# A change to a kernel

A Trainium2 kernel in raw Bass. Each change is traced through the code before it is run; then its result is given, and at the end why.

## The inputs

From the reference program:

~~~python
D_MODEL = 1024
BATCH = 1
SEQ = 1024
DEPTH = 2
GRID_W = 64
CTX_LEN = 256
N_EVEN = (DEPTH + 1) // 2
N_ODD = DEPTH // 2
D_FF = -(-(8 * D_MODEL) // (3 * 256)) * 256
NORM_EPS = 1e-6
D_HY = D_MODEL // 2
HY_ORDER = 2
HY_SHORT = 3
HY_EMB = 33
HY_BANDS = (HY_EMB - 1) // 2
HY_FILTER_ORDER = 64
HY_FAST_DECAY = 0.3
HY_SLOW_DECAY = 1.5
HY_TARGET = 1e-2
MLA_HEADS = 8
MLA_NOPE = 64
MLA_ROPE = 32
MLA_V = 64
MLA_Q_RANK = 384
MLA_KV_RANK = 256
MLA_SCALE = (MLA_NOPE + MLA_ROPE) ** -0.5
ROPE_AXIS = MLA_ROPE // 2
ROPE_BASE = 10000.0
Q_BLOCK = 128
EVEN_IN = (HY_ORDER + 1) * D_HY + MLA_Q_RANK + MLA_KV_RANK + MLA_ROPE
EVEN_MIX = D_HY + MLA_HEADS * MLA_V
D_RNN = 1280
RG_BLOCKS = 10
RG_BW = D_RNN // RG_BLOCKS
RG_CONV = 4
RG_C = 8.0
kernel_name = 'hybrid_hyena_mla_rglru_flow_block'
~~~

The reference program's inputs, by name, type and shape:

~~~text
x: float32 [1, 1024, 1024]
c: float32 [1, 1024]
ctx: float32 [1, 256, 1024]
c_ctx: float32 [1024]
ada_w: float32 [2, 1024, 6144]
ada_b: float32 [2, 6144]
norm1_g: float32 [2, 1024]
norm2_g: float32 [2, 1024]
ffn_w_in: float32 [2, 1024, 5632]
ffn_w_out: float32 [2, 2816, 1024]
ev_w_in: float32 [1, 1024, 2208]
hy_short_w: float32 [1, 3, 1536]
hy_short_b: float32 [1, 1536]
hy_w1: float32 [1, 33, 64]
hy_b1: float32 [1, 64]
hy_w2: float32 [1, 64, 64]
hy_b2: float32 [1, 64]
hy_w3: float32 [1, 64, 1024]
hy_freq: float32 [1, 64]
hy_bias: float32 [1, 2, 512]
mla_q_norm_g: float32 [1, 384]
mla_w_uq: float32 [1, 384, 768]
mla_kv_norm_g: float32 [1, 256]
mla_w_ukv: float32 [1, 256, 1024]
mla_qk_g_q: float32 [1, 96]
mla_qk_g_k: float32 [1, 96]
ev_w_out: float32 [1, 1024, 1024]
rg_w_in: float32 [1, 1024, 2560]
rg_conv_w: float32 [1, 4, 1280]
rg_conv_b: float32 [1, 1280]
rg_w_a: float32 [1, 2, 10, 128, 128]
rg_b_a: float32 [1, 2, 1280]
rg_w_x: float32 [1, 2, 10, 128, 128]
rg_b_x: float32 [1, 2, 1280]
rg_lambda: float32 [1, 2, 1280]
rg_w_out: float32 [1, 1280, 1024]
~~~

## The kernel

This version passes the check below. Parts that the changes do not touch are left out, as marked.

~~~python
import math
from contextlib import ExitStack, contextmanager
import numpy as np
import concourse.bass as bass
from concourse import mybir
F32 = mybir.dt.float32
F32R = mybir.dt.float32r
ACT = mybir.ActivationFunctionType
ALU = mybir.AluOpType
AX_X = mybir.AxisListType.X
P = 128
D = 1024
KT = D // P
LAT, CTX = 1024, 256
T = LAT + CTX
NT = T // P
# ... lines 17 to 23 left out
Q_RANK, KV_RANK, ROPE = 384, 256, 32
NOPE, VD, HEADS = 64, 64, 8
QD = NOPE + ROPE
LT = (Q_RANK + KV_RANK) // P
MLA_SCALE = QD ** -0.5
D_RNN = 1280
RT = D_RNN // P
HID_F = 64
EMB = 33
GRID_W = 64
BANK = 512
CHUNKS = {T: [(0, 512), (512, 512), (1024, 256)], LAT: [(0, 512), (512, 512)]}
N_LAT, R_LAT, M_LAT = 1536, 12, 8
N_CTX, R_CTX, M_CTX = 384, 3, 2
ORDER_LAT = [0, 6, 1, 2, 3, 4, 5]
ORDER_CTX = [0, 4]
# ... lines 40 to 52 left out
SS0 = 2000
WS = KT * P
W0 = SS0 + T
S0 = W0 + 2 * WS
X0 = S0 + 4 * WS
H0 = X0 + KT * T
R0 = H0 + 2 * KT * T
END = (229368 - BASE) // 32 * 8
ATT0 = END - 4 * T
CONSTS = {}
_at = C0
for _name, _len in (("ident", P), ("ones", P), ("mods", 2 * 96), ("coef", 4 * 32), ("gains", 4 * KT), ("ada_b", 2 * 48),
                    ("hy_w", 12 * 3), ("hy_b", 12), ("hy_bias", 8), ("mlp", 3), ("cc", 16), ("silu_c", 16),
                    ("g_lat", 5), ("rg_w", 40), ("rg_b", 10), ("rg_ba", 40), ("rg_lam", 20), ("rg_sp", 80),
# ... lines 67 to 73 stand in the diff
FFN_PAIRS = GROUPS * 3
PHASES = [Phase("ev_in", 9, 9), Phase("ev_out", 4, 4), Phase("ffn0", FFN_PAIRS, GROUPS * 6),
          Phase("rg_in", RT, 3 * RT), Phase("rg_out", KT, KT // 2), Phase("ffn1", FFN_PAIRS, GROUPS * 6)]
PH = {}
_w = _a = 0
for _p in PHASES:
# ... lines 80 to 84 left out
class Steps:
    def __init__(self, eng, sem):
        self.eng, self.sem, self.n, self.extra = eng, sem, 0, 0
# ... lines 88 to 96 left out
        before = self.n
# ... lines 98 to 102 left out
class Kernel:
    def __init__(self, nc, ctx, dram):
        self.nc, self.ctx, self.d, self.placed = nc, ctx, dram, {}
        self.bank = ctx.enter_context(nc.psum_tensor("bank", [P, 8, BANK], F32))
        self.acc = [self.bank[:, 3 * s:3 * s + 3, :].rearrange("p b n -> p (b n)") for s in range(2)]
        self.w = [self.at(f"w_raw{s}", W0 + s * WS, [P, WS]) for s in range(2)]
        self.w_hi = [self.at(f"w_hi{s}", S0 + 2 * s * WS, [P, WS], F32R) for s in range(2)]
        self.w_lo = [self.at(f"w_lo{s}", S0 + (2 * s + 1) * WS, [P, WS], F32R) for s in range(2)]
        self.x = self.at("x", X0, [P, KT, T])
        self.h_hi = self.at("h_hi", H0, [P, KT, T], F32R)
        self.h_lo = self.at("h_lo", H0 + KT * T, [P, KT, T], F32R)
        self.ss = self.at("ss", SS0, [P, T])
        self.c = c = {name: self.at("c_" + name, at, [P, n]) for name, (at, n) in CONSTS.items()}
        self.ident, self.ones, self.mods, self.coef = c["ident"], c["ones"], c["mods"], c["coef"]
        self.gains, self.ada_b, self.cc, self.silu_c = c["gains"], c["ada_b"], c["cc"], c["silu_c"]
        self.hy_w, self.hy_b, self.hy_bias, self.mlp = c["hy_w"], c["hy_b"], c["hy_bias"], c["mlp"]
        self.g_lat, self.stat, self.rstd = c["g_lat"], c["stat"], c["rstd"]
        self.rg_w, self.rg_b, self.rg_ba = c["rg_w"], c["rg_b"], c["rg_ba"]
        self.rg_lam, self.rg_sp = c["rg_lam"], c["rg_sp"]
        self.w_full = [self.sem(f"weights_landed{s}") for s in range(2)]
        self.split_hi = [self.sem(f"weights_hi{s}") for s in range(2)]
        self.split_lo = [self.sem(f"weights_lo{s}") for s in range(2)]
        self.half_done, self.hi_ready, self.h_mid = self.sem("half_done"), self.sem("hi_ready"), self.sem("h_mid")
        self.acc_full = [self.sem(f"sums_ready{s}") for s in range(2)]
        self.acc_free = [self.sem(f"sums_read{s}") for s in range(2)]
        self.stat_full, self.ms_ready, self.sd_ready = self.sem("stat_full"), self.sem("ms_ready"), self.sem("sd_ready")
        self.diag_ready, self.bc_full, self.rr_ready = self.sem("diag_ready"), self.sem("bc_full"), self.sem("rr_ready")
        self.xr_ready, self.h_ready = self.sem("xr_ready"), self.sem("h_ready")
        self.x_new, self.sq_ready, self.ss_done = self.sem("x_new"), self.sem("sq_ready"), self.sem("ss_done")
        self.sqs = 0
    def at(self, name, word, shape, dt=F32):
        key = (word, tuple(shape), str(dt))
        if key not in self.placed:
            self.placed[key] = self.nc.alloc_sbuf_tensor_at(name, shape, dt, offset=BASE + 4 * word)
        return self.placed[key]
    def sem(self, name):
        return self.ctx.enter_context(self.nc.semaphore(name))
# ... lines 140 to 151 left out
def split_hi(k, e, s, pair, sem, count):
    e.wait_ge(k.w_full[s], pair * 16 + 16)
    e.wait_ge(sem, count)
    e.activation(k.w_hi[s][:, :], k.w[s][:, :], ACT.Copy).then_inc(k.split_hi[s], 1)
# ... lines 156 to 159 left out
def product(k, e, s, out, kt, rhs, tokens, at=0, stride=P, first=True, last=True, ready=None, base=0):
    for kk in range(kt):
# ... lines 162 to 165 left out
        passes = ((k.w_hi[s], hi), (k.w_hi[s], lo), (k.w_lo[s], hi))
        for n, (w, x) in enumerate(passes):
            for c, m in CHUNKS[tokens]:
                mm = e.matmul(out[:, c:c + m], w[:, c1:c1 + P], x[:, c:c + m],
                              start=(first and kk == 0 and n == 0), stop=(last and kk == kt - 1 and n == 2))
    return mm
def item(k, e, s, pair, use, rhs, tokens, ready=None, base=0):
    e.wait_ge(k.split_lo[s], pair + 1)
    e.wait_ge(k.acc_free[s], use + 1)
    product(k, e, s, k.acc[s], KT, rhs, tokens, ready=ready, base=base).then_inc(k.acc_full[s], 1)
NORM_TILES = [NT, NT, NT, LAT // P]
class Norm:
    def __init__(self, k, n):
        self.n, self.tiles = n, NORM_TILES[n]
        self.tokens = self.tiles * P
        self.chunks = CHUNKS[self.tokens]
        self.diag = k.at(f"diag{n}", R0, [P, T])
        self.rr = k.at(f"rr{n}", R0 + T, [P, T])
        self.xr = k.at(f"xr{n}", R0 + 2 * T, [P, 2, T])
        self.diags = sum(NORM_TILES[:n])
        self.bcs = sum(len(CHUNKS[t * P]) for t in NORM_TILES[:n])
        self.h_base = n * KT
    def tensor(self, k, e):
        if k.sqs:
            e.wait_ge(k.ss_done, k.sqs)
        for j in range(self.tiles):
            mm = e.matmul(k.bank[:, 6, j:j + 1], k.ss[:, j * P:(j + 1) * P], k.ones[:, 0:1], start=True, stop=True)
        mm.then_inc(k.stat_full, 1)
# ... lines 194 to 199 left out
    def vector(self, k, e, steps):
        t = self.tiles
        e.wait_ge(k.stat_full, self.n + 1)
        e.tensor_scalar(k.stat[:, 0:t], k.bank[:, 6, 0:t], 1.0 / D, EPS, ALU.mult, ALU.add).then_inc(k.ms_ready, 1)
# ... lines 204 to 208 left out
        e.wait_ge(k.rr_ready, self.bcs + len(self.chunks))
        def low(kk):
            e.wait_ge(k.hi_ready, self.h_base + kk + 1)
            e.tensor_tensor(k.h_lo[:, kk, 0:self.tokens], self.xr[:, kk % 2, 0:self.tokens],
                            k.h_hi[:, kk, 0:self.tokens].bitcast(F32), ALU.subtract).then_inc(k.h_ready, 1)
        for kk in range(KT):
# ... lines 215 to 221 left out
    def scalar(self, k, e):
# ... lines 223 to 228 left out
        for kk in range(KT):
            e.wait_ge(k.xr_ready, self.h_base + kk + 1)
            for who, (c0, c1) in enumerate(((0, LAT), (LAT, T))[:1 + (self.tokens > LAT)]):
                at = (n * 2 + who) * 2 * KT + kk
                half = self.xr[:, kk % 2, c0:c1]
# ... lines 234 to 240 left out
class Stream:
    def __init__(self, k):
        words = KT * ADA_M * P
        assert H0 + 30080 + ADA_M * P <= END - words and words <= 4 * WS
        self.w = [k.at(f"ada_w{s}", at, [P, KT, ADA_M * P]) for s, at in enumerate((S0, END - words))]
        self.full = [k.sem(f"ada_landed{s}") for s in range(2)]
        self.sums = [k.sem(f"ada_sums{s}") for s in range(2)]
        self.read = [k.sem(f"ada_read{s}") for s in range(2)]
        self.stored = [k.sem(f"ada_stored{s}") for s in range(2)]
        self.columns = [k.sem(f"ada_columns{s}") for s in range(2)]
        self.row = [k.at(f"ada_row{s}", H0 + 28544 + s * ADA_M * P, [P, ADA_M * P]) for s in range(2)]
        self.out = [k.bank[0:2, 4 + s, 0:ADA_M * P] for s in range(2)]
        self.turned = [k.bank[:, 4 + s, ADA_M * P:ADA_M * (P + 2)] for s in range(2)]
        self.made = self.copied = 0
# ... lines 255 to 261 left out
    def products(self, k, e, count):
        with e.Fori(0, count) as n:
            i = n + self.made
            for s in range(2):
                e.wait_ge(self.full[s], i * 16 + 16)
                e.wait_ge(self.stored[s], i + 1)
                for kk in range(KT):
                    mm = e.matmul(self.out[s], k.silu_c[:, 2 * kk:2 * kk + 2], self.w[s][:, kk, :],
                                  start=(kk == 0), stop=(kk == KT - 1))
                mm.then_inc(self.sums[s], 1)
            for s in range(2):
                e.wait_ge(self.read[s], i + 1)
                for m in range(ADA_M):
                    tr = e.matmul(self.turned[s][:, 2 * m:2 * m + 2], self.row[s][0:2, m * P:(m + 1) * P],
# ... lines 276 to 289 left out
    def coefficients(self, k, e, steps):
# ... lines 291 to 293 left out
        bias = k.ada_b[:, :].unsqueeze(2).to_broadcast([P, 96, 2])
        steps(e.tensor_tensor(mods, mods, bias, ALU.add))
        for n in range(4):
            gain = k.gains[:, n * KT:(n + 1) * KT]
            for who in range(2):
                shift = mods[:, 24 * n:24 * n + 8, who]
                scale = mods[:, 24 * n + 8:24 * n + 16, who]
# ... lines 301 to 304 left out
def butterfly_lat(e, steps, x, y, t):
# ... lines 306 to 311 left out
    def scale(o, a, c, lag=0):
# ... lines 313 to 345 left out
SPREAD_LAT = {0: (0,), 6: (1,), 1: (2, 3), 2: (4, 5), 3: (6, 7), 4: (8, 9), 5: (10, 11)}
SPREAD_CTX = {0: (0,), 4: (2, 3)}
# ... lines 348 to 366 left out
def prologue(k):
# ... lines 368 to 392 left out
    landed, w3_landed, mm_full, arg_ready = k.sem("f_landed"), k.sem("f_w3_landed"), k.sem("f_sums"), k.sem("f_arg")
# ... lines 394 to 398 left out
    before = [sum(npos[p] for p, _ in jobs[:j]) for j in range(5)]
    with nc.Block() as block:
# ... lines 401 to 419 left out
        def _(e):
# ... lines 421 to 424 left out
            for c, n in CHUNKS[T]:
                mm = e.matmul(k.acc[0][0:HID_F, c:c + n], w12[0:EMB, 0:HID_F], zin[0:EMB, c:c + n], start=True, stop=True)
# ... lines 427 to 430 left out
            for c, n in CHUNKS[T]:
                mm = e.matmul(k.acc[0][0:HID_F, c:c + n], w12[0:HID_F, HID_F:2 * HID_F], tmp[0:HID_F, c:c + n],
# ... lines 433 to 436 left out
            for order in range(2):
# ... lines 438 to 446 left out
                for j in (2 * order, 2 * order + 1):
                    part = jobs[j][0]
                    e.wait_ge(xh_ready, j + 1)
                    residues, spread = (ORDER_LAT, SPREAD_LAT) if part == "lat" else (ORDER_CTX, SPREAD_CTX)
# ... lines 451 to 460 left out
        def _(e):
# ... lines 462 to 483 left out
            for order in range(2):
                for t in range(NT):
                    g = order * NT + t
                    e.wait_ge(tile_full, g + 1)
                    e.tensor_tensor(hw[:, t, :], k.bank[:, 6 + g % 2, :], win[:, t, :], ALU.mult).then_inc(hw_ready, 1)
                e.wait_ge(hw_ready, (order + 1) * NT)
# ... lines 490 to 496 left out
                e.sem_inc(xh_ready, 1)
                e.wait_ge(spec_full, before[j + 1])
                butterfly_ctx(e, steps, hw[:, M_LAT:NT], xh)
                e.sem_inc(xh_ready, 1)
# ... lines 501 to 503 left out
        def _(e):
# ... lines 505 to 508 left out
            e.activation(sp[:, 20:40], sp[:, 0:20], ACT.Exp, scale=-1.0).then_inc(acts, 1)
# ... lines 510 to 519 left out
            for j, (part, order) in enumerate(jobs):
# ... lines 521 to 524 left out
                for pos in range(npos[part]):
# ... lines 526 to 528 left out
                    e.activation(spec[:, 2 * pos:2 * pos + 2, :], k.bank[:, b:b + 2, :], ACT.Copy).then_inc(spec_read, 1)
# ... lines 530 to 536 left out
        def _(e):
            for s in range(2):
                e.sem_inc(ada.stored[s], 1)
# ... lines 540 to 546 left out
def even_in(k):
# ... lines 548 to 557 left out
    with nc.Block() as block:
# ... lines 559 to 568 left out
        def _(e):
            norm.scalar(k, e)
            split_hi(k, e, 0, w0, k.acc_full[0], 1)
            with e.Fori(0, HP) as i:
                for s in range(2):
# ... lines 574 to 576 left out
                    e.activation(uc[:, s, :], k.acc[s][:, 0:T], ACT.Identity, scale=taps[:, i * 2 + s, 1:2],
                                 bias=k.hy_b[:, bass.ds(i * 2 + s, 1)]).then_inc(centre, 1)
            for j in range(LT + 1):
# ... lines 580 to 583 left out
                if j < LT:
                    e.activation(lat[:, j, :], k.acc[s][:, 0:T], ACT.Copy).then_inc(k.acc_free[s], 1)
                else:
                    e.activation(rope[0:ROPE, :], k.acc[s][0:ROPE, 0:T], ACT.Copy).then_inc(k.acc_free[s], 1)
        @block.vector
        def _(e):
# ... lines 590 to 592 left out
            with steps.loop(HP, 6) as i:
                for s in range(2):
# ... lines 595 to 608 left out
                    e.sem_inc(done, 1)
# ... lines 610 to 612 left out
        def _(e):
            e.sem_inc(uc_free, 2)
            with e.Fori(0, HP) as i:
                for s in range(2):
# ... lines 617 to 619 left out
                    e.sem_inc(uc_free, 1)
def rotate(e, steps, x, out, cos, sin, t1, heads):
    shape = [P, heads, ROPE]
    steps(e.tensor_tensor(t1, x, cos.unsqueeze(1).to_broadcast(shape), ALU.mult))
    halves = lambda a: a.rearrange("p h (g c) -> p h g c", g=2)
    sb = halves(sin.unsqueeze(1).to_broadcast(shape))
    xv, ov = halves(x), halves(out)
    return t1, xv, sb
def latents(k):
    nc, d = k.nc, k.d
    lat = k.at("lat", R0, [P, LT, T])
# ... lines 631 to 642 stand in the diff
    at = R0 + 8000
    assert at + 5056 <= END
    qb = k.at("qb", at, [P, 2, HEADS, QD])
    kb = k.at("kb", at + 1536, [P, 2, HEADS, QD])
    sqq = k.at("sqq", at + 3072, [P, HEADS, QD])
    sqk = k.at("sqk", at + 3840, [P, HEADS, NOPE])
    sqr = k.at("sqr", at + 4352, [P, ROPE])
    krow = k.at("krow", at + 4384, [P, 1, ROPE])
    kout = k.at("kout", at + 4416, [P, 1, ROPE])
    st = k.at("st", at + 4448, [P, 8])
    ss = k.at("hs", at + 4456, [P, 32])
    rcur = k.at("rcur", at + 4488, [P, 2, P])
    t1 = k.at("rot1", S0 + 2560, [P, HEADS, ROPE])
    t2 = k.at("rot2", S0 + 2816, [P, HEADS, ROPE])
    landed, folded = k.sem("m_landed"), k.sem("m_folded")
    cur, sq_ready = [k.sem(f"m_cur{s}") for s in range(2)], k.sem("m_sq")
    sums, tr_full = k.sem("m_sums"), k.sem("m_tr")
    ms, sd, hsq, hss, hsd, vout, tok = (k.sem("m_" + n) for n in ("ms", "sd", "hsq", "hss", "hsd", "v", "tok"))
    freed = [k.sem(f"m_freed{s}") for s in range(2)]
    steps_sem = k.sem("m_steps")
    HH = HEADS // 2
    qps = lambda s: k.bank[:, 4 * s:4 * s + 2, 0:HH * QD].rearrange("p b (h c) -> p b h c", c=QD)
    kvps = lambda s: k.bank[:, 4 * s + 2:4 * s + 4, :].rearrange("p b (h c) -> p b h c", c=NOPE + VD)
    two = lambda a: a.rearrange("p (b h) c -> p b h c", b=2)
# ... lines 667 to 679 stand in the diff
                    e.tensor_copy(lcur[:, s, :, :], lat[:, :, bass.ds(i * 256 + s * P, P)]).then_inc(cur[s], 1)
                    e.tensor_copy(rcur[0:ROPE, s, :], rope[0:ROPE, bass.ds(i * 256 + s * P, P)]).then_inc(cur[s], 1)
        @block.tensor
        def _(e):
            e.wait_ge(folded, 5)
            with e.Fori(0, NT // 2) as i:
                for s in range(2):
                    e.wait_ge(freed[s], i * 2 + 2)
                    e.wait_ge(cur[s], i * 2 + 2)
                    for half in range(2):
                        for kk in range(3):
                            e.matmul(k.bank[:, 4 * s + half, 0:HH * QD], lcur[:, s, kk, :],
# ... lines 692 to 698 stand in the diff
                        c = 384 if kk < 3 else 386
                        mm = e.matmul(k.bank[:, 4 * s, c:c + 1], sqc[:, s, kk, :], k.ones[:, 0:1],
                                      start=kk in (0, 3), stop=kk in (2, 4))
                    mm.then_inc(sums, 1)
                for s in range(2):
                    e.wait_ge(tok, i * 2 + (s + 1))
                    e.wait_ge(vout, i * 2 + (s + 1))
                    for h in range(HEADS):
                        e.transpose(k.bank[0:QD, 4 * s + h // 4, (h % 4) * P:(h % 4 + 1) * P], qb[:, s, h, :], k.ident[:, :])
                    for h in range(HEADS):
                        mm = e.transpose(k.bank[0:QD, 4 * s + 2 + h // 4, (h % 4) * P:(h % 4 + 1) * P], kb[:, s, h, :],
                                         k.ident[:, :])
                    mm.then_inc(tr_full, 1)
        @block.scalar
        def _(e):
            with e.Fori(0, NT // 2) as i:
                for s in range(2):
                    e.wait_ge(cur[s], i * 2 + 2)
                    e.activation(sqc[:, s, :, :], lcur[:, s, :, :], ACT.Square).then_inc(sq_ready, 1)
                for s in range(2):
                    e.wait_ge(ms, i * 2 + (s + 1))
                    e.activation(st[:, 2:4], st[:, 0:2], ACT.Sqrt).then_inc(sd, 1)
                    e.wait_ge(hss, i * 4 + (2 * s + 1))
# ... lines 722 to 729 stand in the diff
                    e.wait_ge(tr_full, i * 2 + (s + 1))
                    e.activation(qT[0:QD, :, bass.ds(i * 256 + s * P, P)].rearrange("p (b h) c -> p b h c", b=2),
                                 k.bank[0:QD, 4 * s:4 * s + 2, :].rearrange("p b (h c) -> p b h c", c=P),
                                 ACT.Copy).then_inc(freed[s], 1)
        @block.vector
        def _(e):
# ... lines 736 to 746 stand in the diff
                    e.wait_ge(sums, i * 2 + (s + 1))
                    steps(e.tensor_scalar(st[:, 0:1], k.bank[:, 4 * s, 384:385], 1.0 / Q_RANK, EPS, ALU.mult, ALU.add))
                    e.tensor_scalar(st[:, 1:2], k.bank[:, 4 * s, 386:387], 1.0 / KV_RANK, EPS, ALU.mult, ALU.add).then_inc(ms, 1)
                    e.wait_ge(sd, i * 2 + (s + 1))
                    e.reciprocal(st[:, 4:6], st[:, 2:4]).then_inc(hss, 1)
                    e.wait_ge(hsq, i * 6 + (3 * s + 3))
                    e.wait_ge(hss, i * 4 + (2 * s + 1))
                    steps(e.tensor_reduce(ss[:, 0:8], sqq[:, :, 0:NOPE], AX_X, ALU.add), 1)
                    steps(e.tensor_reduce(ss[:, 8:16], sqk[:, :, :], AX_X, ALU.add), 2)
                    steps(e.tensor_reduce(ss[:, 16:24], sqq[:, :, NOPE:QD], AX_X, ALU.add), 3)
                    steps(e.tensor_reduce(ss[:, 24:25], sqr[:, :], AX_X, ALU.add), 2)
                    steps(e.tensor_scalar(ss[:, 0:16], ss[:, 0:16], 1.0 / NOPE, EPS, ALU.mult, ALU.add), 1)
                    e.tensor_scalar(ss[:, 16:25], ss[:, 16:25], 1.0 / ROPE, EPS, ALU.mult, ALU.add).then_inc(hss, 1)
# ... lines 760 to 773 left out
                    for x, out, tmp1, tmp2, n in ((q[:, :, NOPE:QD], q[:, :, NOPE:QD], t1[:, :, :], t2[:, :, :], HEADS),
# ... lines 775 to 778 left out
                        for a in range(2):
                            pick = lambda y, b: y.rearrange("p h (g c) -> p h g c", g=2)[:, :, :, 8 * b:8 * b + 8]
                            si = sin[:, tile, :].rearrange("p (g c) -> p g c", g=2)[:, :, 8 * a:8 * a + 8]
                            steps(e.tensor_tensor(pick(tmp2, a), pick(x, 1 - a),
                                                  si.unsqueeze(1).to_broadcast([P, n, 2, 8]), ALU.mult), 2 - 2 * a)
                        steps(e.tensor_tensor(out, tmp1, tmp2, ALU.add))
                    e.tensor_copy(kk_[:, :, NOPE:QD], kout[:, :, :].to_broadcast([P, HEADS, ROPE])).then_inc(tok, 1)
                for s in range(2):
                    e.wait_ge(tr_full, i * 2 + (s + 1))
                    e.tensor_copy(kT[0:QD, :, bass.ds(i * 256 + s * P, P)].rearrange("p (b h) c -> p b h c", b=2),
                                  k.bank[0:QD, 4 * s + 2:4 * s + 4, :].rearrange("p b (h c) -> p b h c", c=P)
                                  ).then_inc(freed[s], 1)
def attention(k):
# ... lines 792 to 938 stand in the diff
    xh = [k.at(f"h_xh{h}", at + h * 14 * CH, [P, 14, CH]) for h in range(2)]
    yr = [k.at(f"h_yr{h}", at + h * 14 * CH, [P, 2, 1536]) for h in range(2)]
    ys = [k.at(f"h_ys{h}", at + 7168 + h * 14 * CH, [P, 14, CH]) for h in range(2)]
    spec = k.at("h_spec", at + 14336, [P, 14, D_HY])
    gate = k.at("h_gate", at + 21504, [P, CT, T])
    zt = [k.at(f"h_zt{h}", at + 26624 + h * M_LAT * CH, [P, M_LAT, CH]) for h in range(2)]
    cv = [k.at(f"h_cv{h}", at + 26624 + h * M_LAT * CH, [P, 2, LAT]) for h in range(2)]
    z = k.at("h_z", R0, [P, CT, T])
    ti = k.at("h_ti", R0 + 5120, [P, TAB])
    assert R0 + 5120 + TAB <= ATT0 and at + 30720 == R0
    tf = k.at("h_tf", S0, [P, TAB])
# ... lines 950 to 952 left out
    landed, spec_in, gate_in = k.sem("y_landed"), k.sem("y_spec_in"), k.sem("y_gate_in")
# ... lines 954 to 957 left out
    spread = {"lat": SPREAD_LAT, "ctx": SPREAD_CTX}
# ... lines 959 to 967 left out
    sums = lambda h: k.bank[:, 4 * h:4 * h + 3, :].rearrange("p b n -> p (b n)")
    with nc.Block() as block:
        @block.sync
        def _(e):
            e.dma_start(z[:, :, :], d["u"][0:CT].rearrange("m p t -> p m t")).then_inc(landed, 16)
            e.dma_start(tf[:, :], d["tab_f"]).then_inc(landed, 16)
            e.dma_start(ti[:, :], d["tab_i"]).then_inc(landed, 16)
# ... lines 975 to 984 left out
        def _(e):
            e.wait_ge(landed, 48)
            for pair in pairs:
                for j, part, order, h in pair:
# ... lines 989 to 991 left out
                    for m in range(blocks[part]):
                        for c in range(2):
                            tok = tok0[part] + m * P
                            tr = e.transpose(k.bank[:, 4 * h + m // 2, m % 2 * CH + c * P:m % 2 * CH + (c + 1) * P],
                                             z[:, 2 * h + c, tok:tok + P], k.ident[:, :])
                        if m % 2:
                            tr.then_inc(zt_full, 1)
# ... lines 999 to 1006 left out
                for j, part, order, h in pair:
                    e.wait_ge(sp_read, pb[j + 1])
                    for c in range(2):
# ... lines 1010 to 1012 left out
                        for pos, r in enumerate(resid[part]):
                            o = yo[part][r]
                            mm = inverse(e, ti, ys[h], r, pos, c, out[:, o:o + (P if r in (0, 6) else 2 * P)])
                        mm.then_inc(yr_full, 1)
        @block.scalar
        def _(e):
            for pair in pairs:
                for j, part, order, h in pair:
                    for m in range(0, blocks[part], 2):
                        e.wait_ge(zt_full, (zb[j] + m) // 2 + 1)
                        e.activation(zt[h][:, m:m + 2, :].rearrange("p m c -> p (m c)"), k.bank[:, 4 * h + m // 2, :],
                                     ACT.Copy).then_inc(zt_read, 1)
                for j, part, order, h in pair:
                    for c in range(2):
                        e.wait_ge(yr_full, 2 * j + c + 1)
                        e.activation(yr[h][:, c, 0:width[part]], sums(h)[:, 0:width[part]], ACT.Copy).then_inc(yr_read, 1)
# ... lines 1029 to 1146 left out
def even_out(k):
# ... lines 1148 to 1152 left out
    attT = k.at("attT", ATT0, [P, 4, T])
# ... lines 1154 to 1193 left out
def ffn(k, layer):
# ... lines 1195 to 1208 left out
    half = KT // 2
# ... lines 1210 to 1304 left out
def rg_lru(k):
# ... lines 1306 to 1319 left out
    bias = k.rg_ba[:, :].rearrange("p (n g) -> p n g", g=4)
    exp_scale = k.rg_sp[:, 0:20].rearrange("p (n g) -> p n g", g=2)
    tanh_scale = k.rg_sp[:, 60:80].rearrange("p (n g) -> p n g", g=2)
    with nc.Block() as block:
# ... lines 1324 to 1334 left out
        def _(e):
            norm.tensor(k, e)
            with e.Fori(0, RT) as i:
# ... lines 1338 to 1341 left out
                for g in range(4):
                    s = g % 2
                    e.wait_ge(k.acc_free[s], i * 3 + (a0 + 2 + g // 2))
                    for c, n in CHUNKS[T]:
                        mm = e.matmul(k.acc[s][:, c:c + n], gw[:, g, :], xc[:, c:c + n], start=True, stop=True)
# ... lines 1347 to 1453 left out
    half = RT // 2
# ... lines 1455 to 1527 left out
    return tuple(np.concatenate(x, axis=1).astype(np.float32) for x in (fwd, inv))
# ... lines 1529 to 1531 left out
        kk = np.arange(length, dtype=np.float32)
# ... lines 1533 to 1536 left out
        half = length // 2
# ... lines 1538 to 1540 left out
    return (np.ascontiguousarray(np.concatenate(zs, axis=1), dtype=np.float32),
            np.ascontiguousarray(np.concatenate(wins, axis=1), dtype=np.float32))
def _rope_tables():
    row = np.repeat(np.arange(LAT // GRID_W, dtype=np.float32), GRID_W)
    col = np.tile(np.arange(GRID_W, dtype=np.float32), LAT // GRID_W)
    inv = (np.float32(10000.0) ** (-np.arange(0, 16, 2, dtype=np.float32) / np.float32(16))).astype(np.float32)
    cos, sin = np.ones((T, ROPE), np.float32), np.zeros((T, ROPE), np.float32)
# ... lines 1548 to 1555 left out
    kk, mm = w.shape
# ... lines 1557 to 1579 left out
    ri = a["rg_w_in"][0].reshape(KT, P, 2, RT, P)
    ri = ri[:, :, ::-1].transpose(3, 2, 1, 0, 4).reshape(RT, 2, P, WS)
# ... lines 1582 to 1610 left out
def build(nc, arrays):
    dram = {n: nc.dram_tensor("in_" + n, v.shape, mybir.dt.from_np(v.dtype), kind="ExternalInput").ap()
            for n, v in arrays.items()}
    dram["u"] = nc.dram_tensor("u_scratch", (12, P, T), F32, kind="Internal").ap()
    dram["x_kept"] = nc.dram_tensor("x_kept", (P, KT, LAT), F32, kind="Internal").ap()
    dram["spec_lat"] = nc.dram_tensor("spec_lat", (2, P, 14, D_HY), F32, kind="Internal").ap()
    dram["spec_ctx"] = nc.dram_tensor("spec_ctx", (2, P, 4, D_HY), F32, kind="Internal").ap()
    dram["out"] = nc.dram_tensor("out_0", (P, KT, LAT), F32, kind="ExternalOutput").ap()
# ... lines 1619 to 1628 left out
~~~

## The check

Each version is built for the chip and then run in the instruction-level simulator with its race detector on. The run must end, and the outputs must be finite and agree with the reference within bounds. A version can fail by a data race, a semaphore race, a deadlock, NaN or inf, wrong values, a read of memory that it has not written, or a refusal by the build. The simulator fills memory that was never written with NaN and refuses most reads of bytes that still belong to an earlier tile.

## Change 1, to the kernel above

~~~diff
--- before.py
+++ after.py
@@ -67,7 +67,10 @@
                     ("stat", 16), ("rstd", 16)):
     CONSTS[_name] = (_at, _len)
     _at += -(-_len // 8) * 8
-assert _at <= SS0
+assert _at + 320 <= SS0
+COS0 = _at
+V0 = X0 + 20480
+WQ0 = V0 + NT * 4 * 192
 class Phase:
     def __init__(self, name, pairs, uses):
         self.name, self.pairs, self.uses = name, pairs, uses
@@ -631,12 +634,13 @@
     rope = k.at("rope", R0 + 6400, [P, T])
     kT = k.at("kT", X0, [P, HEADS, T])
     qT = k.at("qT", X0 + 10240, [P, HEADS, T])
-    v = k.at("v", X0 + 20480, [P, NT, HEADS * VD])
-    wq = k.at("wq", X0 + 25600, [P, 3, HEADS * QD])
-    wkv = k.at("wkv", X0 + 27904, [P, 2, 1024])
-    gq = k.at("gq", X0 + 29952, [P, QD])
-    gk = k.at("gk", X0 + 30048, [P, QD])
-    cos = k.at("cos", X0 + 30144, [P, NT, ROPE])
+    v = k.at("v", V0, [P, NT, 4, 3, VD])
+    wq = k.at("wq", WQ0, [P, 3, HEADS * QD])
+    wkv = [k.at(f"wkv{n}", at, [P, 1024]) for n, at in enumerate((S0 + 3072, SS0))]
+    gq = k.at("gq", WQ0 + 2304, [P, QD])
+    gk = k.at("gk", WQ0 + 2400, [P, QD])
+    assert WQ0 + 2496 <= R0
+    cos = k.at("cos", COS0, [P, NT, ROPE])
     sin = k.at("sin", R0 + 7680, [P, NT, ROPE])
     lcur = k.at("lcur", S0, [P, 2, LT, P])
     sqc = k.at("sqc", S0 + 1280, [P, 2, LT, P])
@@ -667,13 +671,16 @@
     with nc.Block() as block:
         @block.sync
         def _(e):
-            for t, name in ((wq, "w_uq"), (wkv, "w_ukv"), (cos, "cos"), (sin, "sin")):
+            for t, name in ((wq, "w_uq"), (cos, "cos"), (sin, "sin")):
                 e.dma_start(t[:, :, :], d[name]).then_inc(landed, 16)
+            for kk in range(2):
+                e.dma_start(wkv[kk][:, :], d["w_ukv"][:, kk, :]).then_inc(landed, 16)
             e.dma_start(gq[:, :], d["gq"]).then_inc(landed, 16)
             e.dma_start(gk[:, :], d["gk"]).then_inc(landed, 16)
-            e.wait_ge(landed, 96)
+            e.wait_ge(landed, 112)
         @block.gpsimd
         def _(e):
+            e.memset(v[:, :, :, 1, :], 1.0)
             with e.Fori(0, NT // 2) as i:
                 for s in range(2):
                     e.wait_ge(freed[s], i * 2 + 2)
@@ -692,7 +699,7 @@
                                      wq[:, kk, half * HH * QD:(half + 1) * HH * QD], start=(kk == 0), stop=(kk == 2))
                         for kk in range(2):
                             e.matmul(k.bank[:, 4 * s + 2 + half, :], lcur[:, s, 3 + kk, :],
-                                     wkv[:, kk, half * 512:(half + 1) * 512], start=(kk == 0), stop=(kk == 1))
+                                     wkv[kk][:, half * 512:(half + 1) * 512], start=(kk == 0), stop=(kk == 1))
                     e.transpose(k.bank[:, 4 * s + 1, 384:384 + ROPE], rcur[0:ROPE, s, :], k.ident[0:ROPE, 0:ROPE])
                     e.wait_ge(sq_ready, i * 2 + (s + 1))
                     for kk in range(LT):
@@ -722,8 +729,9 @@
                     e.activation(two(sqq[:, :, :]), qps(s), ACT.Square, scale=st[:, 4:5]).then_inc(hsq, 1)
                     e.activation(two(sqk[:, :, :]), kvps(s)[:, :, :, 0:NOPE], ACT.Square, scale=st[:, 5:6]).then_inc(hsq, 1)
                     e.activation(sqr[:, :], k.bank[:, 4 * s + 1, 384:384 + ROPE], ACT.Square).then_inc(hsq, 1)
-                    e.activation(v[:, i * 2 + s, :].rearrange("p (b h c) -> p b h c", b=2, c=VD), kvps(s)[:, :, :, NOPE:],
-                                 ACT.Copy, scale=st[:, 5:6]).then_inc(vout, 1)
+                    heads = k.bank[:, 4 * s + 2:4 * s + 4, :].rearrange("p b (h e c) -> p (b h) e c", e=2, c=NOPE + VD)
+                    e.activation(v[:, i * 2 + s, :, ::2, :], heads[:, :, :, NOPE:], ACT.Copy, scale=st[:, 5:6]
+                                 ).then_inc(vout, 1)
                     e.wait_ge(hss, i * 4 + (2 * s + 2))
                     e.activation(ss[:, 0:25], ss[:, 0:25], ACT.Sqrt).then_inc(hsd, 1)
                 for s in range(2):
@@ -736,11 +744,11 @@
             for s in range(2):
                 e.sem_inc(freed[s], 2)
             steps = Steps(e, steps_sem)
-            e.wait_ge(landed, 96)
+            e.wait_ge(landed, 112)
             for kk in range(3):
                 e.tensor_scalar(wq[:, kk, :], wq[:, kk, :], k.g_lat[:, kk:kk + 1], None, ALU.mult).then_inc(folded, 1)
             for kk in range(2):
-                e.tensor_scalar(wkv[:, kk, :], wkv[:, kk, :], k.g_lat[:, 3 + kk:4 + kk], None, ALU.mult).then_inc(folded, 1)
+                e.tensor_scalar(wkv[kk][:, :], wkv[kk][:, :], k.g_lat[:, 3 + kk:4 + kk], None, ALU.mult).then_inc(folded, 1)
             with steps.loop(NT // 2, 48) as i:
                 for s in range(2):
                     q, kk_, kr = qb[:, s, :, :], kb[:, s, :, :], k.bank[:, 4 * s + 1, 384:384 + ROPE]
@@ -792,147 +800,159 @@
     nc = k.nc
     kT = k.at("kT", X0, [P, HEADS, T])
     qT = k.at("qT", X0 + 10240, [P, HEADS, T])
-    v = k.at("v", X0 + 20480, [P, NT, HEADS * VD])
-    att = k.at("att_tok", X0 + 25600, [P, NT, HEADS * VD])
-    assert X0 + 30720 == R0 and R0 + 7712 <= ATT0
-    p = k.at("probs", R0, [P, 2, T])
-    pT = k.at("probsT", R0 + 2560, [P, 2, NT, P])
-    qcur = k.at("qcur", R0 + 5120, [P, 2, T])
-    mx = k.at("mx", R0 + 7680, [P, 2])
-    ng = k.at("ng", R0 + 7688, [P, 2])
-    rs = k.at("rs", R0 + 7696, [P, 2])
-    ri = k.at("ri", R0 + 7704, [P, 2])
+    v = k.at("v", V0, [P, NT, 4, 3, VD])
+    at = WQ0
+    k_hi, k_lo, q_hi, q_lo = ([k.at(f"a_{name}{n}", at + (4 * n + m) * T, [P, T], F32R) for n in range(2)]
+                              for m, name in enumerate(("khi", "klo", "qhi", "qlo")))
+    assert at + 8 * T <= ATT0
+    pT = k.at("probsT", S0, [P, 4, BANK])
+    ri = k.at("a_ri", S0 + 4 * BANK, [P, 2, BANK])
+    mx = k.at("a_mx", S0 + 6 * BANK, [P, 2, 16])
     attT = k.at("attT", ATT0, [P, 4, T])
-    q_ready, s_full, mx_ready, p_ready = k.sem("a_q"), k.sem("a_scores"), k.sem("a_max"), k.sem("a_p")
-    t_full, t_read, pv_full, pv_out = k.sem("a_t"), k.sem("a_t_read"), k.sem("a_pv"), k.sem("a_out")
-    max_made, inverse_ready = k.sem("a_max_made"), k.sem("a_inverse")
-    aT_full, aT_read = k.sem("a_aT"), k.sem("a_aT_read")
-    N = 2 * NT
-    TURNS = HEADS // 2
-    kinds = [(hp, j, NT, 0) if j < LAT // P else (hp, j, CTX // P, LAT) for hp in range(2) for j in range(NT)]
-    groups = lambda keys: [(g, min(4, keys - g)) for g in range(0, keys, 4)]
-    G = [sum(len(groups(kind[2])) for kind in kinds[:n]) for n in range(N + 1)]
-    assert N % 2 == 0 and G[N] % 2 == 0
-    class Turn:
-        def __init__(self, i):
-            self.i = i
-        def kind(self, n):
-            return kinds[n % N]
-        def head(self, n):
-            return self.i * 2 + (kinds[n % N][0] + 2 * (n // N))
-        def step(self, n):
-            return self.i * N + n
-        def group(self, n):
-            return self.i * G[N] + (G[n % N] + n // N * G[N])
-    def turns(e, body):
-        with e.Fori(0, TURNS - 1) as i:
-            body(Turn(i), False)
-        body(Turn(TURNS - 1), True)
-    flat = lambda n: k.acc[n % 2]
+    hi_ready, lo_ready, edges = k.sem("a_hi"), k.sem("a_lo"), k.sem("a_edges")
+    s_full, mx_done, m_full, m_row = k.sem("a_scores"), k.sem("a_max"), k.sem("a_max_spread"), k.sem("a_max_row")
+    st_full, p_ready, pv_done, ri_ready, att_done = (k.sem("a_" + n) for n in ("st", "p", "pv", "ri", "att"))
+    KEYS = [(kt, 0, 512, 0) for kt in range(NT)] + [(kt, 512, 512, 1) for kt in range(NT)]
+    KEYS += [(kt, LAT, CTX, 2) for kt in (8, 9)]
+    UNITS = len(KEYS)
+    LAST = {9: 0, 19: 1, 21: 2}
+    MAX_AT = [3, 4, 5, 7, 8, 12, 13, 15, 16, 17]
+    SPREAD_AT = [6, 9, 14, 17, 20]
+    EARLY, AHEAD = 4, 3
+    total = HEADS * UNITS
+    ROWS = (2, 4, 5)
     with nc.Block() as block:
         @block.gpsimd
         def _(e):
-            for h in range(2):
-                e.tensor_copy(qcur[0:QD, h, :], qT[0:QD, h, :]).then_inc(q_ready, 1)
-            with e.Fori(0, TURNS - 1) as i:
-                for hp in range(2):
-                    e.wait_ge(s_full, i * N + (hp * NT + NT))
-                    e.tensor_copy(qcur[0:QD, hp, :], qT[0:QD, i * 2 + (hp + 2), :]).then_inc(q_ready, 1)
+            for n in range(2):
+                e.memset(k_hi[n][96:97, :].bitcast(F32), 1.0).then_inc(edges, 1)
+                e.memset(k_lo[n][96:97, :].bitcast(F32), 0.0).then_inc(edges, 1)
+                e.memset(q_lo[n][96:97, :].bitcast(F32), 0.0).then_inc(edges, 1)
+            for h in range(HEADS):
+                if h >= 2:
+                    e.wait_ge(st_full, (h - 1) * UNITS)
+                e.tensor_copy(k_hi[h % 2][0:QD, :], kT[0:QD, h, :]).then_inc(hi_ready, 1)
+                e.tensor_copy(q_hi[h % 2][0:QD, :], qT[0:QD, h, :]).then_inc(hi_ready, 1)
         @block.tensor
         def _(e):
-            e.sem_inc(pv_out, 2)
-            e.sem_inc(t_read, 2)
-            def scores(t, n, chunks):
-                hp, j, keys, k0 = t.kind(n)
-                if j == 0 and chunks[0] == 0:
-                    e.wait_ge(q_ready, t.head(n) + 1)
-                for c in chunks:
-                    m = min(BANK, keys * P - c * BANK)
-                    if m <= 0:
-                        continue
-                    mm = e.matmul(k.bank[:, 3 * (n % 2) + c, 0:m], qcur[0:QD, hp, j * P:(j + 1) * P],
-                                  kT[0:QD, t.head(n), k0 + c * BANK:k0 + c * BANK + m], start=True, stop=True)
-                    if c == (keys * P - 1) // BANK:
-                        mm.then_inc(s_full, 1)
-            def body(t, ends):
-                for n in range(N):
-                    hp, j, keys, k0 = t.kind(n)
-                    ahead = n + 2 < N or not ends
-                    e.wait_ge(p_ready, t.step(n) + 1)
-                    for g, (g0, m) in enumerate(groups(keys)):
-                        e.wait_ge(t_read, t.group(n) + (g + 1))
-                        if g < 2:
-                            e.wait_ge(pv_out, t.step(n) + (g + 1))
-                        for kt in range(g0, g0 + m):
-                            tr = e.transpose(k.bank[:, 6 + (G[n] + g) % 2, (kt - g0) * P:(kt - g0 + 1) * P],
-                                             p[:, n % 2, kt * P:(kt + 1) * P], k.ident[:, :])
-                        tr.then_inc(t_full, 1)
-                        if ahead:
-                            scores(t, n + 2, [g] if g < len(groups(keys)) - 1 else list(range(g, 3)))
-                    e.wait_ge(t_read, t.group(n) + (len(groups(keys)) + 2))
-                    for kt in range(keys):
-                        mm = e.matmul(k.bank[:, 6 + (G[n + 1] - 1) % 2, 256:256 + VD], pT[:, n % 2, kt, :],
-                                      v[:, k0 // P + kt, bass.ds(t.head(n) * VD, VD)],
-                                      start=(kt == 0), stop=(kt == keys - 1))
-                    mm.then_inc(pv_full, 1)
-            scores(Turn(0), 0, [0, 1, 2])
-            scores(Turn(0), 1, [0, 1, 2])
-            turns(e, body)
-            e.wait_ge(pv_out, 2 + N * TURNS)
-            for t in range(NT):
-                if t >= 8:
-                    e.wait_ge(aT_read, t - 7)
-                for f in range(4):
-                    tr = e.transpose(k.bank[:, t % 8, f * P:(f + 1) * P], att[:, t, f * P:(f + 1) * P], k.ident[:, :])
-                tr.then_inc(aT_full, 1)
+            def scores(h, j):
+                e.wait_ge(hi_ready, 2 * h + 2)
+                if h * NT + j:
+                    e.wait_ge(mx_done, h * NT + j)
+                q = q_hi[h % 2][0:QD, j * P:(j + 1) * P]
+                for c, m in CHUNKS[T] if j < 8 else [(LAT, CTX)]:
+                    out = c if j < 8 else 0
+                    mm = e.matmul(k.acc[0][:, out:out + m], q, k_hi[h % 2][0:QD, c:c + m], start=True, stop=True)
+                mm.then_inc(s_full, 1)
+            def spread(h, p):
+                e.wait_ge(mx_done, h * NT + 2 * p + 2)
+                if h * 5 + p:
+                    e.wait_ge(m_row, h * 5 + p)
+                for n in range(2):
+                    j = 2 * p + n
+                    mm = e.matmul(k.bank[:, 2, 256 + n * P:256 + (n + 1) * P], mx[:, h % 2, j:j + 1].to_broadcast([P, P]),
+                                  k.ident[:, :], start=True, stop=True)
+                mm.then_inc(m_full, 1)
+            def transposed(u):
+                h, (kt, q0, m, c) = u // UNITS, KEYS[u % UNITS]
+                e.wait_ge(lo_ready, 2 * h + 2)
+                e.wait_ge(m_row, h * 5 + ROWS[c])
+                if u >= 3:
+                    e.wait_ge(p_ready, u - 2)
+                n = h % 2
+                passes = ((k_hi, q_hi), (k_hi, q_lo), (k_lo, q_hi))
+                for i, (a, b) in enumerate(passes):
+                    mm = e.matmul(k.bank[:, 3 + u % 3, 0:m], a[n][0:QD + 1, kt * P:(kt + 1) * P], b[n][0:QD + 1, q0:q0 + m],
+                                  start=(i == 0), stop=(i == 2))
+                mm.then_inc(st_full, 1)
+            def values(u):
+                h, (kt, q0, m, c) = u // UNITS, KEYS[u % UNITS]
+                chunk, first = 3 * h + c, u % UNITS in (0, 10, 20)
+                if first and chunk >= 2:
+                    e.wait_ge(att_done, chunk - 1)
+                e.wait_ge(p_ready, u + 1)
+                both = v[:, kt, h // 2, h % 2:h % 2 + 2, :].rearrange("p a c -> p (a c)")
+                e.matmul(k.bank[:, 6 + chunk % 2, 0:m], both, pT[:, u % 4, 0:m], start=first, stop=u % UNITS in LAST
+                         ).then_inc(pv_done, 1)
+            e.wait_ge(edges, 6)
+            for j in range(EARLY):
+                scores(0, j)
+            spread(0, 0)
+            spread(0, 1)
+            for u in range(AHEAD):
+                transposed(u)
+            for u in range(total):
+                h, at = u // UNITS, u % UNITS
+                if u + AHEAD < total:
+                    transposed(u + AHEAD)
+                if u < 3:
+                    for j in (EARLY + 2 * u, EARLY + 2 * u + 1):
+                        scores(0, j)
+                if 1 <= u <= 3:
+                    spread(0, u + 1)
+                if h + 1 < HEADS and at in MAX_AT:
+                    scores(h + 1, MAX_AT.index(at))
+                if h + 1 < HEADS and at in SPREAD_AT:
+                    spread(h + 1, SPREAD_AT.index(at))
+                values(u)
         @block.vector
         def _(e):
-            def maximum(t, n):
-                keys = t.kind(n)[2]
-                e.wait_ge(s_full, t.step(n) + 1)
-                e.reduce_max(mx[:, n % 2:n % 2 + 1], flat(n)[:, 0:keys * P], AX_X).then_inc(max_made, 1)
-                e.wait_ge(max_made, t.step(n) + 1)
-                e.tensor_scalar(ng[:, n % 2:n % 2 + 1], mx[:, n % 2:n % 2 + 1], -MLA_SCALE, None,
-                                ALU.mult).then_inc(mx_ready, 1)
-            def body(t, ends):
-                for n in range(N):
-                    hp, j, keys, k0 = t.kind(n)
-                    if n + 2 < N or not ends:
-                        maximum(t, n + 2)
-                    e.wait_ge(p_ready, t.step(n) + 1)
-                    e.reciprocal(ri[:, n % 2:n % 2 + 1], rs[:, n % 2:n % 2 + 1]).then_inc(inverse_ready, 1)
-                    e.wait_ge(inverse_ready, t.step(n) + 3)
-                    e.wait_ge(pv_full, t.step(n) + 1)
-                    e.tensor_scalar(att[:, j, bass.ds(t.head(n) * VD, VD)], k.bank[:, 6 + (G[n + 1] - 1) % 2, 256:256 + VD],
-                                    ri[:, n % 2:n % 2 + 1], None, ALU.mult).then_inc(pv_out, 1)
-            e.sem_inc(inverse_ready, 2)
-            maximum(Turn(0), 0)
-            maximum(Turn(0), 1)
-            turns(e, body)
+            def low(h):
+                e.wait_ge(hi_ready, 2 * h + 1)
+                e.tensor_tensor(k_lo[h % 2][0:QD, :], kT[0:QD, h, :], k_hi[h % 2][0:QD, :].bitcast(F32), ALU.subtract
+                                ).then_inc(lo_ready, 1)
+                e.wait_ge(hi_ready, 2 * h + 2)
+                e.tensor_tensor(q_lo[h % 2][0:QD, :], qT[0:QD, h, :], q_hi[h % 2][0:QD, :].bitcast(F32), ALU.subtract
+                                ).then_inc(lo_ready, 1)
+            def maximum(h, j):
+                e.wait_ge(s_full, h * NT + j + 1)
+                e.reduce_max(mx[:, h % 2, j:j + 1], k.acc[0][:, 0:T if j < 8 else CTX], AX_X).then_inc(mx_done, 1)
+            def normalise(u):
+                h, (kt, q0, m, c) = u // UNITS, KEYS[u % UNITS]
+                chunk = 3 * h + c
+                own = slice(64 * (h % 2), 64 * (h % 2) + 64)
+                sums = slice(64 - 64 * (h % 2), 128 - 64 * (h % 2))
+                out = k.bank[:, 6 + chunk % 2, 0:m]
+                e.wait_ge(pv_done, u + 1)
+                e.reciprocal(ri[own, chunk % 2, 0:m], out[sums]).then_inc(ri_ready, 1)
+                e.wait_ge(ri_ready, chunk + 1)
+                e.tensor_tensor(attT[own, h // 2, q0:q0 + m], out[own], ri[own, chunk % 2, 0:m], ALU.mult
+                                ).then_inc(att_done, 1)
+            low(0)
+            for j in range(NT):
+                maximum(0, j)
+            for h in range(HEADS):
+                if h + 1 < HEADS:
+                    low(h + 1)
+                    for j in range(5):
+                        maximum(h + 1, j)
+                normalise(h * UNITS + 9)
+                if h + 1 < HEADS:
+                    for j in range(5, NT):
+                        maximum(h + 1, j)
+                normalise(h * UNITS + 19)
+                normalise(h * UNITS + 21)
         @block.scalar
         def _(e):
-            def exps(t, n):
-                keys = t.kind(n)[2]
-                e.wait_ge(mx_ready, t.step(n) + 1)
-                e.wait_ge(inverse_ready, t.step(n) + 1)
-                e.activation(p[:, n % 2, 0:keys * P], flat(n)[:, 0:keys * P], ACT.Exp, bias=ng[:, n % 2:n % 2 + 1],
-                             scale=MLA_SCALE, accum_out=rs[:, n % 2:n % 2 + 1]).then_inc(p_ready, 1)
-            def body(t, ends):
-                for n in range(N):
-                    keys = t.kind(n)[2]
-                    if n + 1 < N or not ends:
-                        exps(t, n + 1)
-                    e.wait_ge(pv_out, t.step(n) + 1)
-                    for g, (g0, m) in enumerate(groups(keys)):
-                        e.wait_ge(t_full, t.group(n) + (g + 1))
-                        e.activation(pT[:, n % 2, g0:g0 + m, :].rearrange("p a b -> p (a b)"),
-                                     k.bank[:, 6 + (G[n] + g) % 2, 0:m * P], ACT.Copy).then_inc(t_read, 1)
-            exps(Turn(0), 0)
-            turns(e, body)
-            for t in range(NT):
-                e.wait_ge(aT_full, t + 1)
-                e.activation(attT[:, :, t * P:(t + 1) * P], k.bank[:, t % 8, :].rearrange("p (f c) -> p f c", c=P),
-                             ACT.Copy).then_inc(aT_read, 1)
+            def row(h, p):
+                e.wait_ge(m_full, h * 5 + p + 1)
+                e.activation(q_hi[h % 2][96:97, 256 * p:256 * (p + 1)], k.bank[96:97, 2, 256:512], ACT.Copy, scale=-1.0
+                             ).then_inc(m_row, 1)
+            def exps(u):
+                kt, q0, m, c = KEYS[u % UNITS]
+                e.wait_ge(st_full, u + 1)
+                if u >= 4:
+                    e.wait_ge(pv_done, u - 3)
+                e.activation(pT[:, u % 4, 0:m], k.bank[:, 3 + u % 3, 0:m], ACT.Exp, scale=MLA_SCALE).then_inc(p_ready, 1)
+            row(0, 0)
+            row(0, 1)
+            for u in range(total):
+                h, at = u // UNITS, u % UNITS
+                exps(u)
+                if 1 <= u <= 3:
+                    row(0, u + 1)
+                if h + 1 < HEADS and at in SPREAD_AT:
+                    row(h + 1, SPREAD_AT.index(at))
 def hyena(k):
     nc, d = k.nc, k.d
     at, CH = X0, D_HY // 2
~~~

### Trace

1. Hunks in order.
   - Constants: room for 320 more words below `SS0`; new `COS0`, `V0`, `WQ0`.
   - `latents` buffers: `v` becomes `[P, NT, 4, 3, VD]`; `wkv` splits into two tiles at `S0 + 3072` and `SS0`; `wq`, `gq`, `gk`, `cos` move.
   - DMA: seven loads, `landed` 112; GpSimd sets the middle slice of `v` to 1.0.
   - Matmul, `v` activation and gain folding follow the new tiles.
   - `attention`: rewritten with F32R hi/lo operands, scores in `k.acc[0]` (banks 0-2), spread maxima in bank 2 columns 256:512, transposed scores in banks 3-5, values in banks 6-7, and new semaphores.

2. Is there room for the layout? The listed constants, each rounded to 8 words, sum to 1048, so `cos` fits if `C0` is at most 632; `C0` is left out. `v` takes 10*4*192 = 7680 words, so `WQ0 = X0 + 28160`. `wq` ends at +30464, `gk` at +30656, and `R0` is `X0 + 30720`. The attention operands take 8*1280 = 10240 words and end at `R0 + 7680`, while the old assert already placed `R0 + 7712` below `ATT0`. These fit.

3. Do the split `wkv` tiles collide? `lcur` covers S0+0..1280, `sqc` 1280..2560, `rot1` 2560..2816, `rot2` 2816..3072. `wkv0` covers 3072..4096, which ends exactly at `X0`. `wkv1` covers 2000..3024, inside `ss` (2000..3280) and below `W0`. The `even_in` norm, which reads `ss`, is in an earlier block. No collision is shown.

4. Are all loads counted? wq, cos, sin, two wkv, gq and gk make 7*16 = 112, matching both waits. `folded` still receives 3+2 = 5.

5. Who writes `v`? The activation writes slices 0 and 2 through `::2`, for an even and an odd head; GpSimd writes slice 1 with ones. For an even head, `values` takes slices 0:2, so partitions 0..63 hold values and 64..127 hold the sums. For an odd head it takes 1:3, reversed. `own` and `sums` match this. All 128 stationary columns are written before the attention block.

6. Is row 96 right? `k_hi` gets 1.0, `k_lo` and `q_lo` get 0.0, and PE waits `edges` 6 (2*3). `q_hi` row 96 gets minus the maximum through `row`. The product is the score minus a per-query rounded maximum. That rounding is common to numerator and sum, so it cancels. Start partition 96 agrees between input and output.

7. Do operand slots get reused safely? For head 2, GpSimd waits `st_full` 22, the completion count of head 0's 22 units, before overwriting slot 0. `low(2)` waits `hi_ready` 5, which follows that wait. `pT` slot u%4 waits `pv_done` u-3, and banks 3..5 wait `p_ready` u-2. At u=4 the first wait is 1, unit 0's values. At the last unit, 175, it is 172. These close.

8. Is there a deadlock? At start PE does `scores(0,0..3)`, `spread(0,0)`, `spread(0,1)`; vector makes maxima 0..3 as they come; scalar does two rows. `transposed(0)` needs `m_row` 2: met. At u=0 scores 4 and 5 are issued, and at u=1 `spread(0,2)` needs `mx_done` 6. At u=7 `transposed(10)` needs `m_row` 4, which scalar supplies after `exps(2)`. At u=20 `values` needs `att_done` 1, and vector normalises unit 9 after head 1's fifth maximum, whose scores came at u=8. At head 7 the next-head work is guarded out. No cycle.

9. Are semaphores ambiguous? `mx_done` is raised only by vector, `m_row` only by scalar, `m_full`, `s_full`, `st_full` and `pv_done` only by PE, `hi_ready` and `edges` only by GpSimd. Their thresholds follow one engine's in-order work.

10. Bank 2 is shared. For j < 8 `scores` writes chunks 0:512, 512:1024, 1024:1280, and the last is bank 2, columns 0:256. `maximum` reads `k.acc[0][:, 0:T]`, including that bank on all partitions. `spread` writes `k.bank[:, 2, 256 + n * P:...]`, the same bank and all partitions. Does some wait keep `spread` away from `maximum`?

11. First trip: `scores(0,3)` waits `mx_done` 3 and then raises `s_full` to 4, which releases `maximum(0,3)`. PE's next instruction is `spread(0,0)`, whose only wait is `mx_done >= 0*10 + 0 + 2`; the value is already 3. Its matmul writes bank 2 while vector may be reading 1280 columns ending in bank 2. Nothing waits for `mx_done` 4. `spread(0,1)` does wait for 4, so only the first is open at that point.

12. Middle trip, head 1: `scores(1,0)`, `(1,1)` and `(1,2)` go out at positions 3, 4, 5. At position 6 `spread(1,0)` waits `mx_done` 12, while the read of score 2 is finished only at 13. The intervening `transposed(9)` and `values(5)` do not wait for it. The same gap repeats for later heads.

13. Does scalar's read close? `row(1,0)` reads `k.bank[96:97, 2, 256:512]` after `m_full`. At position 7 `scores(1,3)` waits only `hi_ready` and `mx_done` 13, not `m_row`, then writes bank 2 columns 0:256. Partition 96 lies in the written quadrant. `row` comes after `exps` of the same position, so an overlap is possible. Vector's maximum can also meet scalar's row in this bank.

14. Do disjoint columns excuse it? The Trainium skill's PSUM page says any two of TensorE, VectorE and ScalarE in one bank and quadrant at once raise a collision, different columns included, and that protection must be by bank × quadrant. So columns 0:256 against 256:512 give no shelter.

15. Values banks: `normalise` reads bank 6 or 7 after `pv_done` of the chunk's last unit, and the next writer of that bank waits `att_done`. Chunk 2 waits 1, chunk 3 waits 2. This closes.

16. Weighing: layout, operand slots and values hold on the printed lines. The memset of F32R rows through a bitcast carries some build risk, on which the Trainium skill does not say. The unordered bank 2 accesses of step 11 arise first, at head 0, and recur in every head. The forecast is a PSUM bank conflict between `spread` and `maximum`; the doubt is whether the detector judges by bank or by bytes.

Verdict before the run: it fails with a data race (chance of passing: 30 in 100).

### Result

The version failed with a data race.

~~~text
PsumBankConflict: PSUM bank conflict (core 0): DVE READ(bank) and the earlier PE WRITE(bank) both use PSUM bank 2, partitions 0-31, and nothing orders them: the earlier instruction is PE instruction #2081 and engine DVE is only synchronized with PE instructions through #2079.
Prior Instruction I-2212 :  PE Matmult out=[dt.float32@bank_set+1408:[[4096, 128], [1, 128]]] in=[dt.float32@c_ident_59_set:[[128, 128], [1, 128]], dt.float32@a_mx_2155_set+1:[[32, 128], [0, 128]]] start_tensor_calc=True stop_tensor_calc=True tile_size=(128, 128) tile_position=(0, 0)  update:S[a_max_spread]++1
Current Instruction I-4157 : DVE TensorReduce wait:S[a_scores]>=4 out=[dt.float32@a_mx_2155_set+3:[[32, 128], [1, 1]]] in=[dt.float32@bank_set:[[4096, 128], [1, 1280]]] op=AluOpType.max axis=AxisListType.X  update:S[a_max]++1
~~~

## Trying a fix

Step 11: I-2212 is `spread(0, 0)`, PE #2081; I-4157, waiting `a_scores` 4, is `maximum(0, 3)`. Steps 12 and 13 name its siblings. `spread` must await every issued bank 2 maximum, and `scores` below 8 every issued `row`; no PSUM bank is spare.

~~~diff
--- before.py
+++ after.py
@@ -822,4 +822,6 @@
     total = HEADS * UNITS
     ROWS = (2, 4, 5)
+    MAXES = ((4, 4, 8, 8, 10), (3, 5, 7, 8, 10))
+    SPREADS = ((0, 0, 0, 0, 2, 2, 2, 2), (0, 0, 0, 1, 1, 2, 2, 3))
     with nc.Block() as block:
         @block.gpsimd
@@ -840,4 +842,6 @@
                 if h * NT + j:
                     e.wait_ge(mx_done, h * NT + j)
+                if j < 8 and h * 5 + SPREADS[h > 0][j]:
+                    e.wait_ge(m_row, h * 5 + SPREADS[h > 0][j])
                 q = q_hi[h % 2][0:QD, j * P:(j + 1) * P]
                 for c, m in CHUNKS[T] if j < 8 else [(LAT, CTX)]:
@@ -846,5 +850,5 @@
                 mm.then_inc(s_full, 1)
             def spread(h, p):
-                e.wait_ge(mx_done, h * NT + 2 * p + 2)
+                e.wait_ge(mx_done, h * NT + MAXES[h > 0][p])
                 if h * 5 + p:
                     e.wait_ge(m_row, h * 5 + p)
~~~

The tables count the bank 2 scores and the spreads issued earlier on PE, for head 0 and for later heads (the last entry of `MAXES` is 10, for the maxima that `spread` reads), so PE, vector and scalar take turns on bank 2. Scores 8 and 9 stay in bank 0 and need no such turn. Every awaited maximum precedes the normalise that needs later values, and every awaited row follows an already fed `exps`, so no cycle appears. A later fault in values or layout, hidden until now, is the main doubt. Chance of passing: 82 in 100.

The patched version passed the check.

The run confirms that the lines build and pass the check; they were not run on a chip. This is a cure: it gives up `spread` overlapping the newest bank 2 maximum. Step 13's `scores(1, 3)` was already ordered; the open write was `scores(1, 0)`, beside `row(0, 4)`, and the other `m_row` waits repeat existing order. "Every awaited row follows an already fed `exps`" is false: `row(0, 0)` and `row(0, 1)` precede `exps(0)`.

## Why change 1 failed

By the Trainium skill's PSUM page, engines must be kept apart by bank and quadrant. Before the change `scores` refilled banks 0 to 5 only after `p_ready`, hence after both reads; banks 6 and 7 were guarded by `t_read` and `pv_out`. A chip can be harmed: by that page a TensorE write meeting a VectorE read raises the collision error, and readers mostly get wrong data. Whether the two overlap in time on a chip was not tried.

The trace in hindsight. The forecast was right. Step 11 decided it, and step 14 supplied the bank rule; the result settles step 16's doubt, since the detector goes by bank.

Step 13 lists the waits of `scores(1, 3)` itself correctly, but its conclusion "so an overlap is possible" is false. Just before `scores(1, 3)`, at u = 7, PE runs `transposed(10)`, which waits `p_ready` 8, the completion of `exps(7)`. Scalar's order is `exps(6)`, `row(1, 0)`, `exps(7)`, so the row has been read.

The gap lies at u = 3 instead: `spread(0, 4)` and `scores(1, 0)` go out in one trip, `transposed(6)` before them waits for nothing on ScalarE later than `exps(3)`, and `row(0, 4)` comes after that. The step's last sentence holds: in the failing version `maximum(1, 2)` can meet `row(1, 0)`. In the patched version `MAXES` closes that and step 12's gap, and `SPREADS` makes `scores(1, 0)` wait `m_row` 5. The build doubt over the bitcast memset is settled: both versions contain it and both were built.

To carry over. When two engines use one PSUM bank and quadrant, even in different columns, look for waits, direct or through other instructions, that order each access against every access of the other engine there, not just against those whose results it consumes.
